# A change to a kernel

A Trainium2 kernel in raw Bass. Each change is traced through the code before it is run; then its result is given, and at the end why.

## The inputs

From the reference program:

~~~python
D_MODEL = 1024
BATCH = 1
SEQ = 512
DEPTH = 1
D_MIX = D_MODEL
HGRN_HEADS = 4
HGRN_HEAD_DIM = 128
D_HGRN = HGRN_HEADS * HGRN_HEAD_DIM
HGRN_CHUNK = 64
TMLP_GROUPS = 4
TMLP_GROUP_DIM = 128
D_TMLP = TMLP_GROUPS * TMLP_GROUP_DIM
TMLP_CHUNK = 128
D_IN = 4 * D_HGRN + 2 * D_TMLP
N_EXPERT_GROUPS = 4
EXPERTS_PER_GROUP = 8
N_EXPERTS = N_EXPERT_GROUPS * EXPERTS_PER_GROUP
TOP_K_IN_GROUP = 2
D_EXPERT = 256
RMS_EPS = 1e-6
LN_EPS = 1e-5
F_FLOOR = 1e-30
kernel_name = "hybrid_hgrn2_tokenmlp_hmoe"
_drawn_inputs = setup_inputs
def setup_inputs(seed: int = 0) -> dict:
    key = jax.random.key(seed)
    ks = jax.random.split(key, 20)
    f32 = jnp.float32
    nrm = lambda k, shape, scale: jax.random.normal(k, shape, f32) * scale
    gain = lambda k, shape: 1.0 + 0.05 * jax.random.normal(k, shape, f32)
    P = TMLP_CHUNK
    return {
        "x": jax.random.normal(ks[0], (BATCH, SEQ, D_MODEL), f32),
        "lb_logits": nrm(ks[1], (DEPTH, D_HGRN), 0.5),
        "norm_mix": gain(ks[2], (DEPTH, D_MODEL)),
        "w_in": nrm(ks[3], (DEPTH, D_MODEL, D_IN), D_MODEL ** -0.5),
        "hgrn_norm": gain(ks[4], (DEPTH, HGRN_HEAD_DIM)),
        "tmlp_ln_g": gain(ks[5], (DEPTH, D_TMLP)),
        "tmlp_ln_b": nrm(ks[6], (DEPTH, D_TMLP), 0.02),
        "w_spatial": nrm(ks[7], (DEPTH, TMLP_GROUPS, P, P), 0.5 * P ** -0.5),
        "b_spatial": 1.0 + nrm(ks[8], (DEPTH, TMLP_GROUPS, P), 0.05),
        "w_out": nrm(ks[9], (DEPTH, D_MIX, D_MODEL), D_MIX ** -0.5),
        "norm_ffn": gain(ks[10], (DEPTH, D_MODEL)),
        "w_router_group": nrm(ks[11], (DEPTH, D_MODEL, N_EXPERT_GROUPS), D_MODEL ** -0.5),
        "w_router_expert": nrm(ks[12], (DEPTH, D_MODEL, N_EXPERTS), D_MODEL ** -0.5),
        "w_gate": nrm(ks[13], (DEPTH, N_EXPERTS, D_MODEL, D_EXPERT), D_MODEL ** -0.5),
        "w_up": nrm(ks[14], (DEPTH, N_EXPERTS, D_MODEL, D_EXPERT), D_MODEL ** -0.5),
        "w_down": nrm(ks[15], (DEPTH, N_EXPERTS, D_EXPERT, D_MODEL), D_EXPERT ** -0.5),
        "norm_final": gain(ks[16], (D_MODEL,)),
    }
def setup_inputs(seed=0):
    import zlib
    import numpy as np
    out = dict(_drawn_inputs(seed))
    spreads = {}
    factors = {'tmlp_ln_g': 2.734, 'tmlp_ln_b': 5.56}
    for name, (base, spread) in spreads.items():
        noise = np.random.default_rng([zlib.crc32(name.encode()), seed]).standard_normal(out[name].shape)
        drawn = base * np.exp(spread * noise) if base else spread * noise
        out[name] = __import__('jax').numpy.asarray(drawn.astype(out[name].dtype))
    for name, factor in factors.items():
        out[name] = (out[name] * factor).astype(out[name].dtype)
    return out
~~~

## The kernel

This version passes the check below. Parts that the changes do not touch are left out, as marked.

~~~python
from contextlib import ExitStack
import concourse.bass as bass
from concourse import mybir
ALU = mybir.AluOpType
ACT = mybir.ActivationFunctionType
AX = mybir.AxisListType.X
F32 = mybir.dt.float32
F32R = mybir.dt.float32r
BF16 = mybir.dt.bfloat16
I32 = mybir.dt.int32
U32 = mybir.dt.uint32
P = 128
RMS_EPS = 1e-6
LN_EPS = 1e-5
F_FLOOR = 1e-30
SLOTS = 64
EMPTY = 4096
LOWEST = -3.0e38
def hybrid_trunk(nc, x, norm_mix, w_in, hgrn_norm, ln_g, ln_b, w_spatial, b_spatial, w_out,
                 norm_ffn, w_rg, w_re, w_gate, w_up, w_down, norm_final, out):
    T, D = x.shape
    NT, KD = T // P, D // P
    G = w_spatial.shape[0]
    C = w_spatial.shape[1]
    NG = w_rg.shape[1]
    NE = w_re.shape[1]
    EPG = NE // NG
    F = w_gate.shape[2]
    KF = F // P
    NL = NG + NE
    HALF = D // 2
    UNIT = 2 * P
    PAIRS = NE // 2
    ROUNDS = T // SLOTS
    LEVELS = C.bit_length() - 1
    assert G * C == HALF and C == P and F == 2 * P and NT == 4 and SLOTS * 2 == P
    assert w_in.shape[1] == 6 * HALF and PAIRS % 2 == 0
    expert_rows = nc.dram_tensor("expert_rows", (2 * T, D), F32, kind="Internal").ap()
    w_in_v = w_in.rearrange("(p k) e -> p k e", k=KD)
    w_out_v = w_out.rearrange("(p k) e -> p k e", k=KD)
    with ExitStack() as ctx:
        def sb(name, shape, dt=F32):
            return ctx.enter_context(nc.sbuf_tensor(name, shape, dt))
        def sem(name):
            return ctx.enter_context(nc.semaphore(name))
# ... lines 46 to 48 left out
        def at(name, first, shape, dt=F32):
            return nc.alloc_sbuf_tensor_at(name, shape, dt, offset=arena_at + 4 * first)
# ... lines 51 to 88 left out
        SPARE = 2
# ... lines 90 to 95 left out
        er = [er_sb[:, t] for t in range(NT)]
        ident = sb("ident", [P, P])
        ones_b = sb("ones_b", [P, P], BF16)
        before_b = sb("before_b", [P, P], BF16)
        level_mask = sb("level_mask", [P, LEVELS, C])
        gain_mix = sb("gain_mix", [P, KD])
        gnorm = sb("gnorm", [P, C])
        ws_raw = sb("ws_raw", [P, G, C])
        wsT = sb("wsT", [P, G, C])
        bs_raw = sb("bs_raw", [G, C])
        bsT = sb("bsT", [P, G])
        gain_ffn = sb("gain_ffn", [P, D])
        wr_g = sb("wr_g", [P, KD, NG])
# ... lines 109 to 123 left out
        def rt(half, *shape):
            n = 1
            for d in shape:
                n *= d
            v = rt_flat[:, rt_used[half]:rt_used[half] + n]
            rt_used[half] += n
            assert rt_used[half] <= (half + 1) * G * T
            if len(shape) == 2:
                return v.rearrange("p (a b) -> p a b", a=shape[0])
            if len(shape) == 3:
                return v.rearrange("p (a b c) -> p a b c", a=shape[0], b=shape[1])
            return v
# ... lines 136 to 168 left out
        bank = ctx.enter_context(nc.psum_tensor("bank", [P, 8, HALF], F32))
# ... lines 170 to 173 left out
        w_hi_ready = sem("w_hi_ready")
        w_lo_ready = sem("w_lo_ready")
        s_const = sem("const_made")
        s_cstep = sem("const_step")
        warm = sem("warm_value")
# ... lines 179 to 185 left out
        hT_hi = sem("hT_hi")
        hT_lo = sem("hT_lo")
        wsT_done = sem("wsT_done")
        wsT_ready = sem("wsT_ready")
        z_done = sem("z_done")
        z_out = sem("z_out")
# ... lines 192 to 270 left out
        SMALL = 8
        COL = [1, 0, 5, 2, 3, 4]
        UNITS_IN, UNITS = 12, 16
        NZ = 2 * NT + 8 * NT
        K_AT, UPDATE_AT, HEADS_AT = 33, 35, 37
        LOGIT_BANK = [4, 6, 5, 4]
        O_BANK, MIX_BANK = [7, 3, 4, 5], [6, 0, 1, 2]
        LEVEL_AT = [2 * NT + 1 + 3 * n for n in range(LEVELS + 1)]
        Z_BANKS = 3
        def more_steps(eng):
            return eng.value_load(steps[0:1, 0:1], min_val=0, max_val=(ROUNDS - 1) * PAIRS // 2)
        def double_steps(eng):
            return more_steps(eng) + PAIRS // 2
        def z_count(blk, t):
            return blk * NT + t + 1 if blk < 2 else 2 * NT + (blk - 2) * 2 * NT + NT + t + 1
        def unit_done(u):
            return 2 * (u + 1) if u < 4 else 2 * NT + (u - 3) * NT
        def pair_w(w, q):
            return w[q * 2:q * 2 + 2] if isinstance(q, int) else w[bass.ds(q * 2, 2)]
        def load_gate_up(sp, b, q):
            for g, w in enumerate((w_gate, w_up)):
                sp.dma_start(wgu[b][:, :, g, :],
                             pair_w(w, q).rearrange("e (p k) f -> p e (k f)", k=KD)).then_inc(wgu_loaded[b], 16)
        def load_down(sp, b, q):
            sp.dma_start(wd[b], pair_w(w_down, q).rearrange("e (p k) d -> p e (k d)", k=KF))\
              .then_inc(wd_loaded[b], 16)
        @block.sync
        def _(sp):
            for t in range(NT):
                sp.dma_start(x_sb[:, t, :], x[t * P:(t + 1) * P, :]).then_inc(s_x[t], 16)
            loads = [(ws_raw[:, :, :], w_spatial.rearrange("g t s -> t g s")),
                     (bs_raw[:, :], b_spatial),
                     (gnorm[:, :], hgrn_norm.unsqueeze(0).to_broadcast([P, C])),
                     (lng[:, :], ln_g.unsqueeze(0).to_broadcast([P, HALF])),
# ... lines 305 to 309 left out
            for u in range(UNITS):
# ... lines 311 to 315 left out
                if u >= 2:
                    sp.wait_ge(w_lo_ready, u - 1)
                sp.dma_start(w_raw[:, u % 2], src).then_inc(raw_loaded[u % 2], 16)
                if u == 1:
# ... lines 320 to 332 left out
            def next_gate_up(b, n, pair):
                sp.wait_ge(gu_done, n)
                load_gate_up(sp, b, pair)
            def next_down(b, n, pair):
                sp.wait_ge(down_done, n)
                load_down(sp, b, pair)
# ... lines 339 to 365 left out
        def _(pool):
            made = [0]
            def step(ins):
                made[0] += 1
                ins.then_inc(s_cstep, 1)
                pool.wait_ge(s_cstep, made[0])
            step(pool.memset(ident[:, :], 0.0))
            pool.affine_select(out=ident[:, :], in_=ident[:, :], compare_op=ALU.not_equal, fill=1.0, base=0,
                               pattern=[[-1, P]], channel_multiplier=1).then_inc(s_const, 1)
            pool.wait_ge(w_hi_ready, 1)
            pool.tensor_tensor(w_lo[:, 0], w_raw[:, 0], w_hi[:, 0].bitcast(F32), ALU.subtract).then_inc(w_lo_ready, 1)
            pool.wait_ge(s_small, 16 * SMALL)
            pool.affine_select(out=ws_raw[:, :, :], in_=ws_raw[:, :, :], compare_op=ALU.is_ge, fill=0.0, base=0,
                               pattern=[[0, G], [-1, C]], channel_multiplier=1).then_inc(s_const, 1)
            step(pool.memset(level_mask[:, :, :], 0.0))
            for n in range(LEVELS):
# ... lines 382 to 387 left out
                last = pool.affine_select(out=right, in_=right, compare_op=ALU.is_ge, fill=0.0, base=h - 1,
                                          pattern=[[2 * h, nb], [0, h]], channel_multiplier=-1)
            last.then_inc(s_const, 1)
            step(pool.memset(ones_b[:, :], 1.0))
            pool.affine_select(out=before_b[:, :], in_=ones_b[:, :], compare_op=ALU.is_gt, fill=0.0, base=0,
                               pattern=[[1, P]], channel_multiplier=-1).then_inc(s_const, 1)
            step(pool.iota(iota_i[:, :], pattern=[[1, P]], base=0, channel_multiplier=0))
            pool.tensor_copy(iota_e[:, :], iota_i[:, 0:NE])
            pool.tensor_copy(iota_s[:, :], iota_i[:, :])
            step(pool.iota(row_i[:, :, :], pattern=[[2 * P, NT], [1, 2]], base=-EMPTY, channel_multiplier=2))
            pool.tensor_copy(row_f[:, :, :], row_i[:, :, :])
            pool.tensor_scalar(first_w[:, :], iota_i[:, 0:NG], -1.0, float(NG), ALU.mult, ALU.add)
            pool.tensor_scalar(limits[:, :], iota_i[:, 0:ROUNDS], float(SLOTS), 0.0, ALU.mult, ALU.add)
            pool.tensor_copy(wr[:, :, 0:NG], wr_g[:, :, :])
            pool.tensor_copy(wr[:, :, NG:NL], wr_e[:, :, :]).then_inc(s_const, 1)
            pool.wait_ge(ln_norm, NT)
            for t in range(NT):
                step(pool.tensor_tensor(v_tok[:, t, :], v_tok[:, t, :], lng[:, :], ALU.mult))
                pool.tensor_tensor(v_tok[:, t, :], v_tok[:, t, :], lnb[:, :], ALU.add).then_inc(vn_ready, 1)
            for t in range(NT):
                pool.wait_ge(z_out, z_count(4, t))
                gt = y_sb[:, t, 0:HALF].rearrange("p (h v) -> p h v", h=G)
                pool.tensor_tensor(gt, gt, gnorm[:, :].unsqueeze(1).to_broadcast([P, G, C]), ALU.mult)\
                    .then_inc(gg_ready, 1)
            for t in range(NT):
                pool.wait_ge(part_ready[0], t + 1)
                pool.wait_ge(h2T_done, t + 1)
                pool.tensor_tensor(h2[:, t, :], h2[:, t, :], h2_part[0][:, t, :], ALU.subtract)\
                    .then_inc(rest_ready, 1)
            for t in range(NT):
                pool.wait_ge(part_ready[1], t + 1)
                pool.wait_ge(rest_ready, t + 1)
                pool.tensor_tensor(h2_part[2][:, t, :], h2[:, t, :], h2_part[1][:, t, :], ALU.subtract)\
                    .then_inc(part_ready[2], 1)
            pool.wait_ge(steps_ready, 1)
            extra = more_steps(pool)
            n_double = extra + PAIRS // 2
            def scatter(b, step_n, limit):
                pool.wait_ge(yo_a, step_n + 1)
                pool.wait_ge(yo_d, step_n + 1)
                src = tab[:, step_n:step_n + 1] if isinstance(step_n, int) else tab[:, bass.ds(step_n, 1)]
                pool.tensor_copy(cur[:, b:b + 1], src).then_inc(cur_ready, 1)
                pool.wait_ge(cur_ready, step_n + 1)
                pool.indirect_dma_start(
                    expert_rows, bass.IndirectOffsetOnAxis(ap=cur[:, b:b + 1], axis=0), yo[b], None,
                    bounds_check=limit(), oob_is_err=False).then_inc(scattered[b], 16)
            pool.wait_ge(tab_ready, 1)
            scatter(0, 0, lambda: 2 * T - 1)
            with pool.If(extra > 0):
                pool.wait_ge(tab_ready, ROUNDS)
            with pool.Fori(1, n_double) as m:
                scatter(1, m * 2 - 1, lambda: pool.snap(m + (2 * T - 1)))
                scatter(0, m * 2, lambda: pool.snap(m + 2 * T))
            scatter(1, n_double * 2 - 1, lambda: pool.snap(n_double + (2 * T - 1)))
            pool.wait_ge(fin_loaded, 16)
            for t in range(2):
                pool.wait_ge(f_scaled, t + 1)
                pool.tensor_tensor(out_sb[:, t, :], out_sb[:, t, :], gain_fin, ALU.mult).then_inc(f_out, 1)
        @block.scalar
        def _(act):
            act.dma_start(gain_mix[:, :], norm_mix.rearrange("(p k) -> p k", k=KD)).then_inc(s_gain, 16)
            act.wait_ge(warm, 1)
            act.activation(stat_f[:, :, 0], stat_f[:, :, 1], ACT.Sqrt)
            for t in range(NT):
                act.wait_ge(s_x[t], 16)
                act.activation(junk[:, t, :], x_sb[:, t, :], ACT.Square, accum_out=stat_x[:, t, 0:1]).then_inc(x_ss, 1)
            act.wait_ge(x_ms, 1)
            act.activation(stat_x[:, :, 2], stat_x[:, :, 1], ACT.Sqrt).then_inc(x_sd, 1)
            def split_high(u):
                act.wait_ge(raw_loaded[u % 2], 16 * (u // 2 + 1))
                if u >= UNITS_IN + 2:
                    act.wait_ge(wo_done, NT * (u - UNITS_IN - 1))
                elif u >= 2:
                    act.wait_ge(z_done, unit_done(u - 2))
                act.activation(w_hi[:, u % 2], w_raw[:, u % 2], ACT.Copy).then_inc(w_hi_ready, 1)
            for t in range(2):
                act.wait_ge(x_rs, 1)
                act.activation(y_sb[:, t, :], x_sb[:, t, :], ACT.Copy, scale=stat_x[:, t, 3:4]).then_inc(xn_act, 1)
            act.wait_ge(s_gain, 16)
            for k in range(KD):
                if k == 2:
                    split_high(0)
                act.wait_ge(xT_done, k + 1)
                act.activation(hi_T[:, k, :], bank[:, k, :], ACT.Copy, scale=gain_mix[:, k:k + 1])\
                   .then_inc(hT_hi, 1)
            act.wait_ge(wsT_done, 1)
            act.activation(wsT[:, :, :].rearrange("p g t -> p (g t)"), bank[:, 5, :], ACT.Copy)
            act.activation(bsT[:, :], bank[:, 6, 0:G], ACT.Copy).then_inc(wsT_ready, 1)
            def k_by_token():
                for h in range(G):
                    act.wait_ge(kt_done, h + 1)
                    act.activation(k_tok[:, h].rearrange("p c k -> p (c k)"), bank[:, 5 + h % 2, :], ACT.Copy)\
                       .then_inc(kt_ready, 1)
            def head_norms():
                for h in range(G):
                    act.wait_ge(o_done, h + 1)
                    if h >= 2:
                        act.wait_ge(o_ms, h - 1)
                    act.activation(squares[:, h % 2, :], bank[:, O_BANK[h], :], ACT.Square).then_inc(o_sq, 1)
                act.wait_ge(o_ms, G + 1)
                act.activation(o_r[:, :, :], o_ss[:, :, :], ACT.Sqrt).then_inc(o_sd, 1)
            split_high(1)
            for u in range(UNITS_IN):
                blk = u // 2
                if u >= 1:
                    split_high(u + 1)
                if blk == 4 and u % 2 == 0:
                    act.wait_ge(bn_done, 1)
                    act.activation(ln_r[:, :], bn2[:, :, 1], ACT.Sqrt).then_inc(ln_sd, 1)
                for n in range(2 if blk < 2 else NT):
                    j = unit_done(u - 1) + n
                    act.wait_ge(z_done, j + 1)
                    if blk < 2:
                        act.activation((fT, qT)[blk][:, j % NT, :], bank[:, j % Z_BANKS, :],
                                       (ACT.Sigmoid, ACT.Silu)[blk]).then_inc(z_out, 1)
                    else:
                        c0 = (u % 2) * UNIT
                        dst = [v_tok[:, n, c0:c0 + UNIT], i_tok[:, n, c0:c0 + UNIT], y_sb[:, n, c0:c0 + UNIT],
                               y_sb[:, n, HALF + c0:HALF + c0 + UNIT]][blk - 2]
                        act.activation(dst, bank[:, j % Z_BANKS, 0:UNIT],
                                       (ACT.Gelu, ACT.Copy, ACT.Silu, ACT.Gelu)[blk - 2]).then_inc(z_out, 1)
                    if j == K_AT:
                        k_by_token()
                    if j == HEADS_AT:
                        head_norms()
            split_high(UNITS_IN + 1)
            for t in range(NT):
                act.wait_ge(yT_done, t + 1)
                act.activation(hi_T[:, :, t * P:(t + 1) * P],
                               bank[:, 2 * (t % 2):2 * (t % 2) + 2, :].rearrange("p a (k t) -> p (a k) t", t=P),
                               ACT.Copy).then_inc(yT_hi, 1)
            split_high(UNITS_IN + 2)
            split_high(UNITS_IN + 3)
            def mean_square(t):
                act.wait_ge(x2_ready, 3 * NT + t + 1)
                act.activation(junk[:, t, :], x_sb[:, t, :], ACT.Square, accum_out=stat_2[:, t, 0:1]).then_inc(x2_ss, 1)
                act.wait_ge(x2_ms, t + 1)
                act.activation(stat_2[:, t, 2:3], stat_2[:, t, 1:2], ACT.Sqrt).then_inc(x2_sd, 1)
            def h2T_out(t):
                act.wait_ge(h2T_done, t + 1)
                act.activation(hT[:, 0:4, t * P:(t + 1) * P],
                               bank[:, 2 * (t % 2), :].rearrange("p (k t) -> p k t", k=4), ACT.Copy).then_inc(h2T_a, 1)
            def part(n, t):
                act.wait_ge(rest_ready if n else h2_ready, t + 1)
                act.activation(h2_part[n][:, t, :], h2[:, t, :], ACT.Copy).then_inc(part_ready[n], 1)
            def logits_T_out(t):
                act.wait_ge(logit_done, t + 1)
                act.activation(logits_T[:, t * P:(t + 1) * P], bank[0:NL, LOGIT_BANK[t], 0:P], ACT.Copy)\
                   .then_inc(logits_T_ready, 1)
            act.activation(stat_x[:, :, 2], stat_x[:, :, 1], ACT.Sqrt)
            mean_square(0)
            mean_square(1)
            part(0, 0)
            mean_square(2)
            h2T_out(0)
            mean_square(3)
            h2T_out(1)
            part(0, 1)
            h2T_out(2)
            part(0, 2)
            h2T_out(3)
            part(0, 3)
            logits_T_out(0)
            logits_T_out(1)
            part(1, 0)
            logits_T_out(2)
            logits_T_out(3)
            for t in range(1, NT):
                part(1, t)
            act.wait_ge(h2_ready, NT)
            act.dma_start(gain_fin, norm_final.unsqueeze(0).to_broadcast([P, D])).then_inc(fin_loaded, 16)
            act.wait_ge(r_dve, 1)
            act.activation(g_exp, g_exp, ACT.Exp).then_inc(r_act, 1)
            act.wait_ge(r_dve, 2)
            act.activation(egap, gap, ACT.Exp).then_inc(r_act, 1)
            act.wait_ge(steps_ready, 1)
            n_double = double_steps(act)
            def gathered_T(n):
                act.wait_ge(hgT_done, n)
                act.activation(hgT[:, 0:4, :], bank[:, 3, :].rearrange("p (k s) -> p k s", k=4), ACT.Copy)\
                   .then_inc(hgT_a, 1)
            def silu(n):
                act.wait_ge(gu_done, n)
                act.activation(silu_g, bank[:, 0, 0:F], ACT.Silu).then_inc(silu_done, 1)
            def hidden_T(n):
                act.wait_ge(hidT_done, n)
                act.activation(hidT, bank[:, 5, 0:F].rearrange("p (k s) -> p k s", k=KF), ACT.Copy)\
                   .then_inc(hidT_ready, 1)
            def rows_out(b, n, uses):
                act.wait_ge(down_done, n)
                if uses is not None:
                    act.wait_ge(scattered[b], uses)
                act.activation(yo[b][:, 0:HALF], bank[:, 1, :], ACT.Copy).then_inc(yo_a, 1)
            gathered_T(1)
            silu(1)
            gathered_T(2)
            hidden_T(1)
            silu(2)
            rows_out(0, 1, None)
            gathered_T(3)
            hidden_T(2)
            silu(3)
            rows_out(1, 2, None)
            gathered_T(4)
            hidden_T(3)
            with act.Fori(1, n_double - 1) as i:
                for b in (1, 0):
                    o = 1 if b else 2
                    silu(i * 2 + (o + 1))
                    rows_out(1 - b, i * 2 + o, i * 16)
                    gathered_T(i * 2 + (o + 2))
                    hidden_T(i * 2 + (o + 1))
            silu(n_double * 2)
            rows_out(0, n_double * 2 - 1, n_double * 16 - 16)
            hidden_T(n_double * 2)
            rows_out(1, n_double * 2, n_double * 16 - 16)
            def scale(t):
                act.wait_ge(f_rs, t + 1)
                act.activation(out_sb[:, t, :], x_sb[:, t, :], ACT.Copy, scale=stat_f[:, t, 3:4]).then_inc(f_scaled, 1)
            for t in range(NT):
                act.wait_ge(f_y, t + 1)
                act.activation(junk_last[:, t, :], x_sb[:, t, :], ACT.Square, accum_out=stat_f[:, t, 0:1])\
                   .then_inc(f_ss, 1)
                act.wait_ge(f_ms, t + 1)
                act.activation(stat_f[:, t, 2:3], stat_f[:, t, 1:2], ACT.Sqrt).then_inc(f_sd, 1)
                if t < 2:
                    scale(t)
        @block.vector
        def _(dve):
            n_link = [0]
            def link(ins):
                n_link[0] += 1
                ins.then_inc(s_dve, 1)
                dve.wait_ge(s_dve, n_link[0])
            dve.memset(stat_f[:, :, 1], 1.0).then_inc(warm, 1)
            dve.memset(tab[:, :], EMPTY)
            dve.wait_ge(x_ss, NT)
            dve.tensor_scalar(stat_x[:, :, 1], stat_x[:, :, 0], 1.0 / D, RMS_EPS, ALU.mult, ALU.add).then_inc(x_ms, 1)
            dve.wait_ge(x_sd, 1)
            dve.reciprocal(stat_x[:, :, 3], stat_x[:, :, 2]).then_inc(x_rs, 1)
            dve.wait_ge(x_rs, 1)
            for t in range(2, NT):
                dve.tensor_scalar(y_sb[:, t, :], x_sb[:, t, :], stat_x[:, t, 3:4], None, ALU.mult)\
                   .then_inc(xn_ready, 1)
            def split_low(u):
                dve.wait_ge(w_hi_ready, u + 1)
                dve.tensor_tensor(w_lo[:, u % 2], w_raw[:, u % 2], w_hi[:, u % 2].bitcast(F32), ALU.subtract)\
                   .then_inc(w_lo_ready, 1)
            for k in range(KD):
                dve.wait_ge(hT_hi, k + 1)
                dve.scalar_tensor_tensor(out=lo_T[:, k, :], in0=bank[:, k, :], scalar=gain_mix[:, k:k + 1],
                                         in1=hi_T[:, k, :].bitcast(F32), op0=ALU.mult, op1=ALU.subtract)\
                   .then_inc(hT_lo, 1)
            split_low(1)
            for h in range(G):
                if h >= 2:
                    split_low(h)
                dve.wait_ge(z_out, h + 1)
                dve.tensor_scalar(kT[:, h, :], fT[:, h, :], -1.0, 1.0, ALU.mult, ALU.add)
                dve.tensor_scalar(fT[:, h, :], fT[:, h, :], F_FLOOR, None, ALU.max).then_inc(fk_ready, 1)
            def merge(n, h):
                j = 1 << (n - 1)
                f = fT[:, h, :].rearrange("p (b two j) -> p b two j", two=2, j=j)
                dve.wait_ge(decayed, n * G + h + 1)
                dve.tensor_tensor(f[:, :, 1, j - 1], f[:, :, 1, j - 1], f[:, :, 0, j - 1],
                                  ALU.mult).then_inc(f_merged, 1)
            def level(n):
                for h in range(G):
                    u = n * G + h
                    dve.wait_ge(attn_done, u + 1)
                    src = bank[:, 5 + h % 2, :].rearrange("p (c t) -> p c t", c=NT)
                    if n == 0:
                        dve.wait_ge(s_const, 5)
                        dve.tensor_tensor(attn[:, h], src, ident[:, :].unsqueeze(1).to_broadcast([P, NT, C]),
                                          ALU.mult).then_inc(attn_kept, 1)
                        dve.wait_ge(fk_ready, G)
                        dve.tensor_tensor(qT[:, h, :], qT[:, h, :], fT[:, h, :], ALU.mult).then_inc(decayed, 1)
                        continue
                    dve.wait_ge(attn_kept, u - G + 1)
                    j = 1 << (n - 1)
                    mask = level_mask[:, n - 1, :].rearrange("p (b two j) -> p b two j", two=2, j=j)[:, :, 1, :]
                    dve.copy_predicated(
                        attn[:, h].rearrange("p c (b two j) -> p c b two j", two=2, j=j)[:, :, :, 1, :],
                        mask.unsqueeze(1).to_broadcast([P, NT, C // (2 * j), j]).bitcast(I32),
                        bank[:, 5 + h % 2, 0:T // 2].rearrange("p (c b j) -> p c b j", c=NT, j=j))\
                       .then_inc(attn_kept, 1)
                    q, k, f = (a[:, h, :].rearrange("p (b two j) -> p b two j", two=2, j=j) for a in (qT, kT, fT))
                    nb = T // (2 * j)
                    if n >= 2:
                        dve.wait_ge(f_merged, (n - 2) * G + h + 1)
                    dve.wait_ge(decayed, (n - 1) * G + h + 1)
                    dve.tensor_tensor(q[:, :, 1, :], q[:, :, 1, :],
                                      f[:, :, 0, j - 1:j].to_broadcast([P, nb, j]), ALU.mult)
                    dve.tensor_tensor(k[:, :, 0, :], k[:, :, 0, :],
                                      f[:, :, 1, j - 1:j].to_broadcast([P, nb, j]), ALU.mult).then_inc(decayed, 1)
                    if h >= 1:
                        merge(n, h - 1)
                if n >= 1:
                    merge(n, G - 1)
            split_low(4)
            split_low(5)
            level(0)
            level(1)
            split_low(6)
            for t in range(NT):
                dve.wait_ge(z_out, z_count(2, t))
                for g in range(G):
                    last = dve.bn_stats(bn6[:, t, g, :], v_tok[:, t, g * C:(g + 1) * C])
                link(last)
                for g in range(G):
                    last = dve.bn_aggr(bn2[:, t * G + g, :], bn6[:, t, g, :])
            link(last)
            dve.tensor_scalar(bn2[:, :, 1], bn2[:, :, 1], LN_EPS, None, ALU.add).then_inc(bn_done, 1)
            level(2)
            split_low(7)
            level(3)
            split_low(8)
            level(4)
            level(5)
            split_low(9)
            dve.wait_ge(ln_sd, 1)
            link(dve.reciprocal(ln_r[:, :], ln_r[:, :]))
            for t in range(NT):
                for g in range(G):
                    n = t * G + g
                    last = dve.tensor_scalar(v_tok[:, t, g * C:(g + 1) * C], v_tok[:, t, g * C:(g + 1) * C],
                                             bn2[:, n, 0:1], ln_r[:, n:n + 1], ALU.subtract, ALU.mult)
# ... lines 715 to 747 left out
            dve.wait_ge(z_out, NZ)
            dve.wait_ge(wsT_ready, 1)
            for g in range(G):
                dve.wait_ge(mixed_done, g + 1)
                u = y_sb[:, :, HALF + g * C:HALF + (g + 1) * C]
                dve.scalar_tensor_tensor(out=u, in0=bank[:, MIX_BANK[g], :].rearrange("p (n c) -> p n c", n=NT),
                                         scalar=bsT[:, g:g + 1], in1=u, op0=ALU.add, op1=ALU.mult)\
                   .then_inc(y_ready, 1)
            def residual(u, t):
                v = NT * u + t
                cols = x_sb[:, t, u * UNIT:(u + 1) * UNIT]
                dve.wait_ge(wo_done, v + 1)
                dve.tensor_tensor(cols, cols, bank[:, 5 + v % 3, 0:UNIT], ALU.add).then_inc(x2_ready, 1)
# ... lines 761 to 772 left out
            def norm_sum(t):
                dve.wait_ge(x2_ss, t + 1)
                dve.tensor_scalar(stat_2[:, t, 1:2], stat_2[:, t, 0:1], 1.0 / D, RMS_EPS, ALU.mult, ALU.add)\
                   .then_inc(x2_ms, 1)
            def norm_scale(t):
                dve.wait_ge(x2_sd, t + 1)
                link(dve.reciprocal(stat_2[:, t, 3:4], stat_2[:, t, 2:3]))
                dve.scalar_tensor_tensor(out=h2[:, t, :], in0=x_sb[:, t, :], scalar=stat_2[:, t, 3:4],
                                         in1=gain_ffn[:, :], op0=ALU.mult, op1=ALU.mult).then_inc(h2_ready, 1)
            def h2T_out(t):
                dve.wait_ge(h2T_done, t + 1)
                dve.tensor_copy(hT[:, 4:8, t * P:(t + 1) * P],
                                bank[:, 2 * (t % 2) + 1, :].rearrange("p (k t) -> p k t", k=4)).then_inc(h2T_d, 1)
            LAST = UNITS - UNITS_IN - 1
# ... lines 787 to 844 left out
            def slots_of(c):
                dve.tensor_scalar(round_rank, rank, float(-c * SLOTS), None, ALU.add).then_inc(s_dve, 1)
                n_link[0] += 1
                dve.wait_ge(s_dve, n_link[0])
                dve.tensor_tensor(in_round[:, c % 2, :, :],
                                  iota_s[:, 0:SLOTS].unsqueeze(1).to_broadcast([P, NT * 2, SLOTS]),
                                  round_rank.unsqueeze(2).to_broadcast([P, NT * 2, SLOTS]), ALU.is_equal)\
                   .then_inc(round_ready, 1)
            def later_slots_of(c):
                dve.tensor_scalar(round_rank, rank, float(-c * SLOTS), None, ALU.add).then_inc(later_step, 1)
                dve.wait_ge(later_step, c)
                dve.tensor_tensor(in_round[:, c % 2, :, :],
                                  iota_s[:, 0:SLOTS].unsqueeze(1).to_broadcast([P, NT * 2, SLOTS]),
                                  round_rank.unsqueeze(2).to_broadcast([P, NT * 2, SLOTS]), ALU.is_equal)\
                   .then_inc(round_ready, 1)
            def table_of(c):
                dve.wait_ge(slots_done, c + 1)
                dve.tensor_scalar(tab[:, c * PAIRS:(c + 1) * PAIRS], bank[:, 6 + c % 2, 0:PAIRS],
                                  float(EMPTY), None, ALU.add).then_inc(tab_ready, 1)
            def place_tokens(n):
                dve.tensor_tensor(fills[:, :, :], iota_s[:, :].unsqueeze(1).to_broadcast([P, NT * 2, P]),
                                  slot_no[:, :].unsqueeze(2).to_broadcast([P, NT * 2, P]), ALU.is_equal)\
                   .then_inc(fills_ready, 1)
                dve.wait_ge(fills_ready, n)
            def merge_choices(b, n):
                by_choice = fills[:, :, :].rearrange("p (t j) s -> p t j s", j=2)
                dve.tensor_tensor(slot_of[:, b], by_choice[:, :, 0, :], by_choice[:, :, 1, :], ALU.add)\
                   .then_inc(slot_of_ready, 1)
                dve.tensor_scalar(slot_no[:, :], slot_no[:, :], float(-P), None, ALU.add).then_inc(slot_no_moved, 1)
                dve.wait_ge(slot_of_ready, n)
                dve.wait_ge(slot_no_moved, n)
            def slots_filled(b, n):
                place_tokens(n)
                merge_choices(b, n)
            def gathered_T(n):
                dve.wait_ge(hgT_done, n)
                dve.tensor_copy(hgT[:, 4:8, :], bank[:, 4, :].rearrange("p (k s) -> p k s", k=4)).then_inc(hgT_d, 1)
# ... lines 882 to 903 left out
            table_of(0)
            slots_filled(0, 3)
            dve.wait_ge(steps_ready, 1)
            extra = more_steps(dve)
            with dve.If(extra > 0):
                for c in range(1, ROUNDS):
                    later_slots_of(c)
                    table_of(c)
            n_double = extra + PAIRS // 2
            def hidden(n):
                dve.wait_ge(silu_done, n)
                dve.tensor_tensor(hid, silu_g, bank[:, 0, F:2 * F], ALU.mult).then_inc(hid_ready, 1)
            def rows_out(b, n, uses):
                dve.wait_ge(down_done, n)
                if uses is not None:
                    dve.wait_ge(scattered[b], uses)
                dve.tensor_copy(yo[b][:, HALF:D], bank[:, 2, :]).then_inc(yo_d, 1)
            hidden(1)
            gathered_T(2)
            slots_filled(1, 4)
            hidden(2)
            rows_out(0, 1, None)
            gathered_T(3)
            slots_filled(0, 5)
            hidden(3)
            rows_out(1, 2, None)
            gathered_T(4)
            slots_filled(1, 6)
            with dve.Fori(1, n_double - 1) as i:
                for b in (1, 0):
                    o = 1 if b else 2
                    hidden(i * 2 + (o + 1))
                    rows_out(1 - b, i * 2 + o, i * 16)
                    gathered_T(i * 2 + (o + 2))
                    slots_filled(1 - b, i * 2 + (o + 4))
            hidden(n_double * 2)
            rows_out(0, n_double * 2 - 1, n_double * 16 - 16)
            rows_out(1, n_double * 2, n_double * 16 - 16)
            def combine(t):
                dve.wait_ge(er_loaded[2 * t], 16)
                link(dve.scalar_tensor_tensor(out=x_sb[:, t, :], in0=er[t][:, 0, :], scalar=w_top[:, 0, t:t + 1],
                                              in1=x_sb[:, t, :], op0=ALU.mult, op1=ALU.add))
                dve.wait_ge(er_loaded[2 * t + 1], 16)
                dve.scalar_tensor_tensor(out=x_sb[:, t, :], in0=er[t][:, 1, :], scalar=w_top[:, 1, t:t + 1],
                                         in1=x_sb[:, t, :], op0=ALU.mult, op1=ALU.add).then_inc(f_y, 1)
            def last_norm(t):
                dve.wait_ge(f_ss, t + 1)
                dve.tensor_scalar(stat_f[:, t, 1:2], stat_f[:, t, 0:1], 1.0 / D, RMS_EPS, ALU.mult, ALU.add)\
                   .then_inc(f_ms, 1)
                dve.wait_ge(f_sd, t + 1)
                if t < 2:
                    dve.reciprocal(stat_f[:, t, 3:4], stat_f[:, t, 2:3]).then_inc(f_rs, 1)
                    return
                link(dve.reciprocal(stat_f[:, t, 3:4], stat_f[:, t, 2:3]))
                dve.scalar_tensor_tensor(out=out_sb[:, t, :], in0=x_sb[:, t, :], scalar=stat_f[:, t, 3:4],
                                         in1=gain_fin, op0=ALU.mult, op1=ALU.mult).then_inc(f_last, 1)
            dve.wait_ge(fin_loaded, 16)
            combine(0)
            for t in range(1, NT):
                combine(t)
                last_norm(t - 1)
            last_norm(NT - 1)
        @block.tensor
        def _(pe):
            def transposes(dst, src_of, n, done):
                for a in range(n):
                    last = pe.transpose(dst(a), src_of(a), ident[:, :])
                last.then_inc(done, 1)
            pe.wait_ge(s_const, 1)
            pe.wait_ge(xn_act, 2)
            pe.wait_ge(xn_ready, 2)
            for k in range(KD):
                transposes(lambda t: bank[:, k, t * P:(t + 1) * P], lambda t: y_sb[:, t, k:D:KD], NT, xT_done)
            pe.wait_ge(hT_lo, KD)
            pe.wait_ge(s_const, 2)
            for g in range(G):
                pe.transpose(bank[:, 5, g * C:(g + 1) * C], ws_raw[:, g, :], ident[:, :])
            pe.transpose(bank[:, 6, 0:G], bs_raw[:, :], ident[0:G, 0:G]).then_inc(wsT_done, 1)
            def scores(n):
                for h in range(G):
                    u = n * G + h
                    if u < 2:
                        pe.wait_ge(wsT_ready, 1)
                    else:
                        pe.wait_ge(attn_kept, u - 1)
                    if n == 0:
                        pe.wait_ge(z_out, G + h + 1)
                        pe.wait_ge(fk_ready, h + 1)
                    else:
                        pe.wait_ge(decayed, u - G + 1)
                    for c in range(NT):
                        k_c, q_c = kT[:, h, c * C:(c + 1) * C], qT[:, h, c * C:(c + 1) * C]
                        if n == 0:
                            last = pe.matmul(bank[:, 5 + h % 2, c * C:(c + 1) * C], k_c, q_c, start=True, stop=True)
                        else:
                            j = 1 << (n - 1)
                            last = pe.matmul(bank[:, 5 + h % 2, c * C // 2:(c + 1) * C // 2]
                                             .rearrange("p (b j) -> p b j", j=j), k_c,
                                             q_c.rearrange("p (b two j) -> p b two j", two=2, j=j)[:, :, 1, :],
                                             start=True, stop=True)
                    last.then_inc(attn_done, 1)
            def product(dst, left, right):
                parts = [(0, 0), (0, 1), (1, 0)]
                for k in range(KD):
                    for n, (a, b) in enumerate(parts):
                        last = pe.matmul(dst, left[a](k), right[b](k), start=(k == 0 and n == 0),
                                         stop=(k == KD - 1 and n == 2))
                return last
            def tokens(t):
                return [lambda k: hi_T[:, k, t * P:(t + 1) * P], lambda k: lo_T[:, k, t * P:(t + 1) * P]]
            def unit(u):
                return [lambda k: w_hi[:, u % 2, k, :], lambda k: w_lo[:, u % 2, k, :]]
            def k_by_token():
                for h in range(G):
                    pe.wait_ge(decayed, LEVELS * G + h + 1)
                    if h < 2:
                        pe.wait_ge(attn_kept, (LEVELS + 1) * G)
                    else:
                        pe.wait_ge(kt_ready, h - 1)
                    transposes(lambda c: bank[:, 5 + h % 2, c * C:(c + 1) * C],
                               lambda c: kT[:, h, c * C:(c + 1) * C], NT, kt_done)
            def updates():
                pe.wait_ge(kt_ready, G)
                for h in range(G):
                    if h >= 2:
                        pe.wait_ge(state_ready, h - 1)
                    for c in range(NT - 1):
                        last = pe.matmul(bank[:, 5 + h % 2, c * C:(c + 1) * C], k_tok[:, h, c, :],
                                         i_tok[:, c, h * C:(h + 1) * C], start=True, stop=True)
                    last.then_inc(upd_done, 1)
            def heads():
                for h in range(G):
                    pe.wait_ge(state_ready, h + 1)
                    for c in range(NT):
                        cols = bank[:, O_BANK[h], c * C:(c + 1) * C]
                        last = pe.matmul(cols, attn[:, h, c, :], i_tok[:, c, h * C:(h + 1) * C],
                                         start=True, stop=(c == 0))
                        if c:
                            last = pe.matmul(cols, qT[:, h, c * C:(c + 1) * C], states[:, h, c - 1, :],
                                             start=False, stop=True)
                    last.then_inc(o_done, 1)
            def mix(g):
                pe.matmul(bank[:, MIX_BANK[g], :].rearrange("p (n c) -> p n c", n=NT), wsT[:, g, :],
                          v_tok[:, :, g * C:(g + 1) * C], start=True, stop=True).then_inc(mixed_done, 1)
            pe.wait_ge(hT_lo, KD)
            for u in range(UNITS_IN):
                pe.wait_ge(w_lo_ready, u + 1)
                for n in range(2 if u < 4 else NT):
                    j = unit_done(u - 1) + n
                    if j >= Z_BANKS:
                        pe.wait_ge(z_out, j - Z_BANKS + 1)
                    if u < 4:
                        cols = slice(n * P, (n + 1) * P)
                        last = product(bank[:, j % Z_BANKS, :],
                                       [lambda k: w_hi[:, u % 2, k, cols], lambda k: w_lo[:, u % 2, k, cols]],
                                       [lambda k: hi_T[:, k, :], lambda k: lo_T[:, k, :]])
                    else:
                        last = product(bank[:, j % Z_BANKS, 0:UNIT], tokens(n), unit(u))
                    last.then_inc(z_done, 1)
                    if j in LEVEL_AT:
                        scores(LEVEL_AT.index(j))
                    if j == K_AT:
                        k_by_token()
                    if j == UPDATE_AT:
                        updates()
                    if j == HEADS_AT:
                        heads()
                        pe.wait_ge(vn_ready, NT)
                        mix(0)
            pe.wait_ge(z_out, NZ)
            for g in range(1, G):
                mix(g)
            def width_first(src, t, read_a, read_b, done):
                if t >= 2:
                    pe.wait_ge(read_a, t - 1)
                    pe.wait_ge(read_b, t - 1)
                transposes(lambda k: bank[:, 2 * (t % 2) + k // 4, (k % 4) * P:(k % 4 + 1) * P],
                           lambda k: src[:, t, k:D:KD], KD, done)
            def project(u, t):
                v = NT * u + t
                if v >= 3:
                    pe.wait_ge(x2_ready, v - 2)
                pe.wait_ge(yT_lo, t + 1)
                pe.wait_ge(w_lo_ready, UNITS_IN + u + 1)
                product(bank[:, 5 + v % 3, 0:UNIT], tokens(t), unit(u)).then_inc(wo_done, 1)
            def h2_T(t):
                pe.wait_ge(h2_ready, t + 1)
                width_first(h2, t, h2T_a, h2T_d, h2T_done)
            def route(t):
                pe.wait_ge(h2T_a, t + 1)
                pe.wait_ge(h2T_d, t + 1)
                if t == 3:
                    pe.wait_ge(logits_T_ready, 1)
                for k in range(KD):
                    last = pe.matmul(bank[0:NL, LOGIT_BANK[t], 0:P], wr[:, k, :], hT[:, k, t * P:(t + 1) * P],
                                     start=(k == 0), stop=(k == KD - 1))
                last.then_inc(logit_done, 1)
            def logits_by_token(t):
                pe.wait_ge(logits_T_ready, t + 1)
                pe.transpose(bank[:, 7, t * NL:(t + 1) * NL], logits_T[:, t * P:(t + 1) * P], ident[0:NL, 0:NL])\
                  .then_inc(logit_back, 1)
            pe.wait_ge(y_ready, G)
            width_first(y_sb, 0, yT_hi, yT_lo, yT_done)
            width_first(y_sb, 1, yT_hi, yT_lo, yT_done)
            project(0, 0)
            width_first(y_sb, 2, yT_hi, yT_lo, yT_done)
            project(0, 1)
            width_first(y_sb, 3, yT_hi, yT_lo, yT_done)
            project(0, 2)
            project(0, 3)
            for v in range(NT, NT * (UNITS - UNITS_IN) - 1):
                project(v // NT, v % NT)
            h2_T(0)
            project(UNITS - UNITS_IN - 1, NT - 1)
            h2_T(1)
            route(0)
            h2_T(2)
            route(1)
            h2_T(3)
            route(2)
            route(3)
            for t in range(NT):
                logits_by_token(t)
            pe.wait_ge(rank_ops, 1)
            for t in range(NT + 1):
                cols = bank[:, 5, t * NE:(t + 1) * NE]
                for s in range(min(t + 1, NT)):
                    last = pe.matmul(cols, before_b[:, :] if s == t else ones_b[:, :], hot_b[:, s, :],
                                     start=(s == 0), stop=(s == min(t, NT - 1)))
            last.then_inc(rank_done, 1)
            def slot_rows(c):
                pe.wait_ge(round_ready, c + 1)
                if c >= 2:
                    pe.wait_ge(tab_ready, c - 1)
                for n in range(2 * NT):
                    for parity in range(2):
                        last = pe.matmul(bank[parity * SLOTS:(parity + 1) * SLOTS, 6 + c % 2, 0:PAIRS],
                                         in_round[:, c % 2, n, :], deal[:, n, parity, :],
                                         start=(n == 0), stop=(n == 2 * NT - 1))
                last.then_inc(slots_done, 1)
            def gathered_T(b, n):
                pe.wait_ge(slot_of_ready, n)
                for k in range(KD):
                    for t in range(NT):
                        for p, part in enumerate(h2_part):
                            last = pe.matmul(bank[:, 3 + k // 4, (k % 4) * P:(k % 4 + 1) * P], part[:, t, k:D:KD],
                                             slot_of[:, b, t, :], start=(t == 0 and p == 0),
                                             stop=(t == NT - 1 and p == 2))
                last.then_inc(hgT_done, 1)
            def gate_up(b, n, uses):
                pe.wait_ge(hgT_a, n)
                pe.wait_ge(hgT_d, n)
                pe.wait_ge(wgu_loaded[b], uses * 2)
                for k in range(KD):
                    for e in range(2):
                        w = wgu[b][:, e].rearrange("p g (k f) -> p g k f", k=KD)
                        last = pe.matmul(
                            bank[e * SLOTS:(e + 1) * SLOTS, 0, :].rearrange("p (g f) -> p g f", g=2),
                            hgT[:, k, e * SLOTS:(e + 1) * SLOTS], w[:, :, k, :],
                            start=(k == 0), stop=(k == KD - 1))
                last.then_inc(gu_done, 1)
            def hidden_T(n):
                pe.wait_ge(hid_ready, n)
                transposes(lambda k: bank[:, 5, k * P:(k + 1) * P], lambda k: hid[:, k:F:KF], KF, hidT_done)
# ... lines 1168 to 1228 left out
_INS = ["x", "norm_mix", "w_in", "hgrn_norm", "tmlp_ln_g", "tmlp_ln_b", "w_spatial", "b_spatial", "w_out",
        "norm_ffn", "w_router_group", "w_router_expert", "w_gate", "w_up", "w_down", "norm_final"]
def kernel(**inputs):
# ... lines 1232 to 1236 left out
    for name in _INS:
# ... lines 1238 to 1241 left out
        args.append(nc.dram_tensor(name + "_in", a.shape, F32, kind="ExternalInput").ap())
    out = nc.dram_tensor("out", arrays["x_in"].shape, F32, kind="ExternalOutput").ap()
# ... lines 1244 to 1247 left out
~~~

## The check

Each version is built for the chip and then run in the instruction-level simulator with its race detector on. The run must end, and the outputs must be finite and agree with the reference within bounds. A version can fail by a data race, a semaphore race, a deadlock, NaN or inf, wrong values, a read of memory that it has not written, or a refusal by the build. The simulator fills memory that was never written with NaN and refuses most reads of bytes that still belong to an earlier tile.

## Change 1, to the kernel above

~~~diff
--- before.py
+++ after.py
@@ -463,16 +463,12 @@
             for t in range(2):
                 act.wait_ge(x_rs, 1)
                 act.activation(y_sb[:, t, :], x_sb[:, t, :], ACT.Copy, scale=stat_x[:, t, 3:4]).then_inc(xn_act, 1)
+            split_high(0)
             act.wait_ge(s_gain, 16)
             for k in range(KD):
-                if k == 2:
-                    split_high(0)
                 act.wait_ge(xT_done, k + 1)
                 act.activation(hi_T[:, k, :], bank[:, k, :], ACT.Copy, scale=gain_mix[:, k:k + 1])\
                    .then_inc(hT_hi, 1)
-            act.wait_ge(wsT_done, 1)
-            act.activation(wsT[:, :, :].rearrange("p g t -> p (g t)"), bank[:, 5, :], ACT.Copy)
-            act.activation(bsT[:, :], bank[:, 6, 0:G], ACT.Copy).then_inc(wsT_ready, 1)
             def k_by_token():
                 for h in range(G):
                     act.wait_ge(kt_done, h + 1)
@@ -500,6 +496,10 @@
                     if blk < 2:
                         act.activation((fT, qT)[blk][:, j % NT, :], bank[:, j % Z_BANKS, :],
                                        (ACT.Sigmoid, ACT.Silu)[blk]).then_inc(z_out, 1)
+                        if j == 1:
+                            act.wait_ge(wsT_done, 1)
+                            act.activation(wsT[:, :, :].rearrange("p g t -> p (g t)"), bank[:, 5, :], ACT.Copy)
+                            act.activation(bsT[:, :], bank[:, 6, 0:G], ACT.Copy).then_inc(wsT_ready, 1)
                     else:
                         c0 = (u % 2) * UNIT
                         dst = [v_tok[:, n, c0:c0 + UNIT], i_tok[:, n, c0:c0 + UNIT], y_sb[:, n, c0:c0 + UNIT],
@@ -638,6 +638,7 @@
                 dve.scalar_tensor_tensor(out=lo_T[:, k, :], in0=bank[:, k, :], scalar=gain_mix[:, k:k + 1],
                                          in1=hi_T[:, k, :].bitcast(F32), op0=ALU.mult, op1=ALU.subtract)\
                    .then_inc(hT_lo, 1)
+            dve.wait_ge(w_lo_ready, 1)
             split_low(1)
             for h in range(G):
                 if h >= 2:
@@ -974,11 +975,11 @@
             pe.wait_ge(xn_ready, 2)
             for k in range(KD):
                 transposes(lambda t: bank[:, k, t * P:(t + 1) * P], lambda t: y_sb[:, t, k:D:KD], NT, xT_done)
-            pe.wait_ge(hT_lo, KD)
-            pe.wait_ge(s_const, 2)
-            for g in range(G):
-                pe.transpose(bank[:, 5, g * C:(g + 1) * C], ws_raw[:, g, :], ident[:, :])
-            pe.transpose(bank[:, 6, 0:G], bs_raw[:, :], ident[0:G, 0:G]).then_inc(wsT_done, 1)
+            def mixing_weights():
+                pe.wait_ge(s_const, 2)
+                for g in range(G):
+                    pe.transpose(bank[:, 5, g * C:(g + 1) * C], ws_raw[:, g, :], ident[:, :])
+                pe.transpose(bank[:, 6, 0:G], bs_raw[:, :], ident[0:G, 0:G]).then_inc(wsT_done, 1)
             def scores(n):
                 for h in range(G):
                     u = n * G + h
@@ -1060,6 +1061,8 @@
                     else:
                         last = product(bank[:, j % Z_BANKS, 0:UNIT], tokens(n), unit(u))
                     last.then_inc(z_done, 1)
+                    if j == 1:
+                        mixing_weights()
                     if j in LEVEL_AT:
                         scores(LEVEL_AT.index(j))
                     if j == K_AT:
~~~

### Trace

1. The hunks, in order.
 - Scalar: `split_high(0)` moves from the `k == 2` trip to before `act.wait_ge(s_gain, 16)`. It touches `w_raw[:, 0]`, `w_hi[:, 0]`, `raw_loaded[0]`, `w_hi_ready`.
 - Scalar: the `wsT_done` wait and the two copies into `wsT` and `bsT` (banks 5 and 6) leave the place before `split_high(1)`.
 - Scalar: those lines come back after the `z_out` increment of `j == 1`.
 - Vector: `dve.wait_ge(w_lo_ready, 1)` is added before `split_low(1)`.
 - Tensor: the weight transposes become `mixing_weights()`, and one `pe.wait_ge(hT_lo, KD)` is dropped.
 - Tensor: `mixing_weights()` is called after the product of `j == 1`.

2. Early `split_high(0)`. It waits `raw_loaded[0] >= 16`, and with u=0 neither `wo_done` nor `z_done` is asked for. For u=0 the sync queue has no `w_lo_ready` wait, since that starts at u>=2. Lines 311 to 315 of that loop are left out, so nothing is claimed about them. Can the scalar queue block the load it needs? In the printed lines the first load depends on no scalar result. The tensor transposes need `xn_act >= 2`, which stands before the moved call, and `xn_ready >= 2`, which needs `x_rs`. No printed cycle appears.

3. Does the earlier write to `w_hi[:, 0]` reach bytes still in use? The arena layout is left out. The old place came after `xT_done >= 2`, so the new one gives up only the ordering after the first two transposes and the `xn_ready` operations. Those read `y_sb` and `x_sb`. `y_sb` was still read for k=2..7 when the old write took place, so it was already required to be disjoint. `x_sb` is used again by `residual`, so it has to survive as well. The `junk` squares are earlier scalar work, and `x_ms >= 1`, which follows the vector wait `x_ss >= NT`, has been waited on. No printed access conflicts.

4. Without the `wsT_done` wait, `split_high(1)` runs right after the eight hT copies. It needs `raw_loaded[1] >= 16` and writes `w_hi[:, 1]`. The scalar engine has by then passed `xT_done >= 8`, so all reads of `y_sb` by the transposes are complete. What the removed wait also gave was an indirect order: `wsT_done` needed `s_const >= 2`, which the pool issues after its `w_lo[:, 0]` subtract.

5. Was that order needed by `w_lo_ready`? Pool makes increment 1, vector makes increment 2 from `split_low(1)`. Now `w_hi_ready` may reach 2 while the pool subtract is still running. Sync for u=2 waits `w_lo_ready >= 1` before overwriting `w_raw[:, 0]`, and the tensor engine for u=0 waits `>= 1` before reading `w_lo[:, 0]`. A vector increment first would satisfy both wrongly. The added `dve.wait_ge(w_lo_ready, 1)` holds the vector queue until value 1, and only the pool can give it. So value 1 is always pool's and value 2 always vector's. Later calls `split_low(2)` onward are all vector, behind the same wait. The suspicion is closed by that line.

6. Can the added wait hang? Pool waits `w_hi_ready >= 1`, which `split_high(0)` gives before anything that depends on vector's `split_low`. Before it, pool only makes `ident`. The vector loop for `hT_lo` needs `hT_hi`, which needs `xT_done` and `s_gain`. Everything is reachable.

7. `mixing_weights` position. `unit_done(-1) = 0` and u=0 has two trips, so `j` is 0 then 1; `unit_done(0) = 2`, so `j == 1` occurs once. On the scalar side `j == 1` is also u=0, n=1, with blk 0, inside the `blk < 2` branch. The function is defined before the loop.

8. Banks 5 and 6. The x transposes wrote them at k=5 and 6, scalar and vector read them. The remaining `pe.wait_ge(hT_lo, KD)` stands before `for u in range(UNITS_IN)`, so all vector reads are complete, and each of those came after the matching `hT_hi`, so scalar reads are too. Products j=0,1,2 use banks 0,1,2. Bank 5 is next written by `scores(0)`: `LEVEL_AT[0] = 9`. For u<2 it waits `wsT_ready >= 1`, which covers both scalar copies: the Trainium skill's PSUM page gives ScalarE as strict FIFO, and the increment is attached to the second copy. Scalar reads of banks 5 and 6 therefore meet no tensor write there; vector first reads them after `attn_done`.

9. Deadlock at `j == 1`. Tensor waits `s_const >= 2`: pool needs `w_hi_ready >= 1` and `s_small >= 128`. Some of the code that issues the small loads is left out. Formerly `w_hi_ready = 2`, and so `w_lo_ready = 2`, required `s_const >= 2`; the small loads therefore could not depend on `w_lo_ready >= 2`. The new chain asks for less. Scalar increments `z_out` to 2 before it waits `wsT_done`, and tensor does not need scalar between product 1 and the transposes. Afterwards j=2 needs `w_lo_ready >= 2`, given by vector from `w_hi_ready >= 2` issued before the scalar loop. j=3 needs `z_out >= 1`, j=4 needs 2, j=5 needs 3, all in reach once scalar passes the copies.

10. Middle and late trips. Scalar u=1 calls `split_high(2)`: `raw_loaded[0] >= 32`, `z_done >= 2`. The second load waits `w_lo_ready >= 1`, which is the pool subtract; that subtract followed `w_hi_ready >= 1`, so both readers of `w_raw[:, 0]` are finished. Vector `split_low(2)` waits `w_hi_ready >= 3`, behind `z_done >= 2`, so overwriting `w_lo[:, 0]` is after unit 0's products. Sync for u=3 waits 2, after vector has read `w_raw[:, 1]`.

11. Sources and consumers of the mixing data. `ws_raw` and `bs_raw` are read after `s_const >= 2`, which follows `s_small`; pool's masking carries that increment. `wsT` is first used in `mix(0)` at `j == 37`, after `scores` waited `wsT_ready` on the same tensor queue. `bsT` is read by vector after `dve.wait_ge(wsT_ready, 1)`. The operands and dtypes of the transposes and copies are unchanged, so no new legality question arises.

12. Weighing. No printed fault remains. The riskiest new access is the vector's `split_low(1)` running beside pool's first subtract, closed by the added wait on `w_lo_ready`; the bank 5 transposes are closed by the remaining `hT_lo` wait and `wsT_ready`. The residual doubt is the left-out sync lines and arena layout. The forecast is a pass.

Verdict before the run: it passes the check (chance of passing: 92 in 100).

### Result

The version passed the check.

## Why change 1 passed

A near version failed with a semaphore race:

~~~text
SemaphoreRace: DVE (I-808) increments semaphore 109:w_lo_ready from 1 to 2 and is not ordered after SP (I-89)'s wait for it >= 1, which can be met by Pool (I-236) (incremented it to 1) and also by this update: on hardware the wait may pass after either.
~~~

From that version to this one:

~~~diff
--- before.py
+++ after.py
@@ -639,4 +639,5 @@
                                          in1=hi_T[:, k, :].bitcast(F32), op0=ALU.mult, op1=ALU.subtract)\
                    .then_inc(hT_lo, 1)
+            dve.wait_ge(w_lo_ready, 1)
             split_low(1)
             for h in range(G):
~~~

The riskiest place is `w_lo_ready`. Pool makes the first increment, after subtracting into `w_lo[:, 0]`; Vector's `split_low(1)` makes the second. Sync's wait for u=2 and the tensor wait for u=0 both ask only for a value of at least 1.

Before the change, Scalar waited for `wsT_done` ahead of `split_high(1)`. That needed `s_const` at 2, whose second increment Pool issues after its subtract, so Vector could not get `w_hi_ready` at 2 earlier. Moving the `wsT_done` wait behind `j == 1` removes this chain.

`dve.wait_ge(w_lo_ready, 1)` replaces it. Before Vector issues `split_low(1)` only Pool can supply value 1, so Vector's increment always comes second.

The near version differs in this line alone. Its message names DVE I-808 raising `w_lo_ready` from 1 to 2, unordered after SP I-89's wait for 1, which Pool I-236 can also meet. The deciding rule is the message's: the wait may pass after either increment. By the code, an early pass could let Sync reload `w_raw[:, 0]` while Pool still reads it (not run).

The moved transposes hold too: `pe.wait_ge(hT_lo, KD)` stands before the unit loop, and `scores(0)` waits for `wsT_ready`.

On a chip. No chip run of this version is shown, and a pass in the simulator leaves that open.

The trace in hindsight. The forecast was right. Step 5 decided it, on the same ground as the near version's message; step 4 had found the lost order.

Step 3 is false in "gives up only the ordering after the first two transposes and the `xn_ready` operations": the old place also followed `act.wait_ge(s_gain, 16)` and, through the transposes, `s_const` at 1. Neither guards the split's operands in printed code.

Step 8 is false in "vector first reads them after `attn_done`": the `lo_T` loop reads banks 5 and 6 earlier, at k=5 and k=6, as the step itself says.

Steps 2, 3 and 9 left doubts about unprinted sync lines and arena layout; the pass settles these for the simulator only.

To carry over. When a moved wait used to delay one of two engines that increment the same semaphore, check that the later increment still cannot come before the earlier one, for every wait that asks for the lower value.
